# A change to a kernel

A Trainium2 kernel in raw Bass. Each change is traced through the code before it is run; then its result is given, and at the end why.

## The inputs

From the reference program:

~~~python
D_MODEL = 1024
BATCH = 1
SEQ = 256
DEPTH = 4
CTX_LEN = 256
GRID_W = 64
N_MIXERS = 3
WIDTH = D_MODEL
POOL_WINDOWS = (2, 4, 8, 16)
N_POOL_GROUPS = 4
POOL_GROUP = WIDTH // N_POOL_GROUPS
HEAD_DIM = 64
N_HEADS = WIDTH // HEAD_DIM
WIN_ROWS_MAX = 8
WIN_COLS = 16
CONV_WIDTH = 3
EPS = 1e-6
N_POOL_LAYERS = (DEPTH + 2) // 3
N_NA_LAYERS = (DEPTH + 1) // 3
N_CONV_LAYERS = DEPTH // 3
DEPTH_2 = 2
CHUNK = 64
D_HEAD = 64
QBLOCK = 128
ROPE_THETA = 10000.0
A_HEADS = 4
A_DV = 2 * D_HEAD
B_HEADS = 8
B_LOOKBACK = 8
B_BAND = (B_LOOKBACK + 1) * CHUNK
B_MAX_REL = 256
B_REL_SIZE = CHUNK + B_MAX_REL
C_HEADS = 4
C_DV = 2 * D_HEAD
N_BRANCH = 3
D_FF = 2816
A_QK = A_HEADS * 2 * D_HEAD
A_V = A_HEADS * A_DV
B_QKV = B_HEADS * D_HEAD
C_QK = C_HEADS * D_HEAD
C_V = C_HEADS * C_DV
SPLITS = (A_QK, A_QK, A_V, B_QKV, B_QKV, B_QKV, C_QK, C_QK, C_V, C_V, N_BRANCH * D_MODEL)
IN_COLS = sum(SPLITS)
_drawn_inputs = setup_inputs
def setup_inputs(seed=0):
    out = dict(first_inputs(seed))
    for name, value in second_inputs(seed + 1).items():
        if name != "x":
            out[name + "_2"] = value
    return out
def setup_inputs(seed=0):
    import zlib
    import numpy as np
    out = dict(_drawn_inputs(seed))
    spreads = {}
    factors = {'norm_g': 2.746,
     'na_rpb': 8.0,
     'conv_db': 8.0,
     'ffn1_norm_2': 3.905,
     'a_q_norm_2': 7.157,
     'a_k_norm_2': 6.998,
     'a_lambda_k1_2': 3.426,
     'a_subln_2': 13.165,
     'b_q_norm_2': 8.0,
     'b_k_norm_2': 8.0,
     'c_out_norm_2': 6.845,
     'ffn2_norm_2': 3.981,
     'b_rel_bias_2': 3.465}
    for name, (base, spread) in spreads.items():
        noise = np.random.default_rng([zlib.crc32(name.encode()), seed]).standard_normal(out[name].shape)
        drawn = base * np.exp(spread * noise) if base else spread * noise
        out[name] = __import__('jax').numpy.asarray(drawn.astype(out[name].dtype))
    for name, factor in factors.items():
        out[name] = (out[name] * factor).astype(out[name].dtype)
    return out
~~~

## The kernel

This version passes the check below. Parts that the changes do not touch are left out, as marked.

~~~python
from contextlib import ExitStack
import concourse.bass as bass
from concourse import mybir
F32 = mybir.dt.float32
F32R = mybir.dt.float32r
ALU = mybir.AluOpType
ACT = mybir.ActivationFunctionType
AX = mybir.AxisListType
P = 128
D = 1024
SEQ = 256
NT = SEQ // P
KC = D // P
EPS = 1e-6
DEPTH = 4
HD = 64
GRID_W = 64
NA_HEADS = 16
RPB_C = 31
RPB_HEAD = 15 * RPB_C
LAYERS = 2
FF = 2816
FFB = 352
IN_COLS = 7680
REL_HEAD = 320
# ... lines 26 to 33 stand in the diff
ADA_ORDER = (0, 2, 1, 3) + tuple(range(4, DEPTH * ADA_COLS))
# ... lines 35 to 38 left out
C_COND, C_FFN1, C_MIX, C_FFN2, C_PSCALE, C_DW, C_DB, C_ADAB, C_NORMG = 0, 16, 32, 48, 64, 80, 104, 112, 208
NCOL = 240
# ... lines 41 to 62 left out
PLAN = [("p0_in", 16, 4), ("p0_grp", 2, 2), ("p0_out", 8, 2), ("na_in", 32, 8), ("na_out", 8, 2),
        ("cv_in", 32, 8), ("cv_out", 8, 2), ("p3_in", 16, 4), ("p3_grp", 2, 2), ("p3_out", 8, 2)]
# ... lines 65 to 67 left out
G0, B0, GN = {}, {}, {}
_g = _b = 0
for _name, _ng, _nb in PLAN:
    G0[_name], B0[_name], GN[_name] = _g, _b, _ng
    _g, _b = _g + _ng, _b + _nb
GROUPS = _g
def group_size(g):
    return 2 * FFB if any(G0[s] <= g < G0[s] + GN[s] for s in G0 if s[:4] in ("f1_i", "f2_i")) else SLOT
SIZES = [group_size(g) for g in range(GROUPS)]
# ... lines 77 to 82 left out
        self.sem, self.name, self.n, self.marks = sem, name, 0, marks
    def one(self, what):
        self.n += 1
        self.marks[self.name, what] = self.n
        return 1
    def count(self, what):
        return self.marks.get((self.name, what), 1)
def on(base, step, i):
    return base if i is None else i * step + base
def free(ap, dims, at=0):
    return bass.AP(ap.tensor, ap.offset + at, [list(ap.ap[0])] + [list(d) for d in dims])
def program(nc, I, out, marks):
    na_rows = nc.dram_tensor("na_rows", (GRID_W, NA_ROW), F32, kind="Internal").ap()
    rel_rows = nc.dram_tensor("rel_rows", (LAYERS, P, REL_PITCH), F32, kind="Internal").ap()
    with ExitStack() as ctx:
        def sb(name, shape, dt=F32):
# ... lines 99 to 107 stand in the diff
        x_res = sb("x_res", [P, NT, D])
        proj = sb("proj", [P, NT * IN_COLS])
        bias = sb("bias", [P, 3072])
        qt = sb("qt", [P, 24, SEQ])
        pt = sb("pt", [P, 2048])
        ident = sb("ident", [P, P])
        diag_mask = sb("diag_mask", [P, 2 * P])
        na_mask = sb("na_mask", [P, SEQ])
        cols = sb("cols", [P, NCOL])
# ... lines 117 to 124 left out
        stat = sb("stat", [P, 64])
        rstat = sb("rstat", [P, 64])
# ... lines 127 to 130 left out
        xt_lo.append(nc.alloc_sbuf_tensor_at("xt_lo_ctx", [P, KC, SEQ], F32R, offset=where + KC * SEQ * 4))
# ... lines 132 to 138 stand in the diff
        hi_done = sem("hi_done")
        lo_done = sem("lo_done")
        group_used = sem("group_used")
        acc_free = [sem("acc_free0"), sem("acc_free1")]
# ... lines 143 to 150 left out
        pe_done, act_done, dve_done = sem("pe_done"), sem("act_done"), sem("dve_done")
        pe_s, act_s, dve_s = (Signal(x, n, marks) for x, n in ((pe_done, "pe"), (act_done, "act"), (dve_done, "dve")))
        def reads(b, i=None):
            return on(b // 2 + 2, 1, i)
# ... lines 155 to 174 left out
        def na_rows_of(u, dims, at=0):
            where, o = ((full, 0), (full, 1024), (proj, CTX_RES))[u % 3]
# ... lines 177 to 184 stand in the diff
        def plain_rope(half=None):
# ... lines 186 to 189 left out
        def end_of(stage):
            return G0[stage] + GN[stage] - 1
        def pj(col, n, width, t=None, at=0, p0=0, p1=P):
            base = proj[p0:p1, 0:1]
            if t is None:
                return free(base, [[width, NT], [1, n]], at + col)
            return free(base, [[1, n]], at + t * width + col)
        block = ctx.enter_context(nc.Block())
        @block.sync
        def _(sp):
# ... lines 200 to 208 stand in the diff
            def ada_weights(a):
# ... lines 210 to 217 left out
            def load_bias(hp):
                for h, t, rq in ((h, t, rq) for h in range(2) for t in range(NT) for rq in range(2)):
                    src = bass.AP(na_rows.tensor, (2 * hp + h) * RPB_HEAD + (7 - 2 * t - rq) * RPB_C + 15,
                                  [[NA_ROW - 1, GRID_W], [RPB_C, 4], [1, GRID_W]])
                    sp.dma_start(free(bias[64 * rq:64 * rq + 64, 0:1], [[64, 4], [1, GRID_W]],
                                      (hp % 2) * 1024 + h * 512 + t * 256), src).then_inc(bias_in[hp % 2], 16)
            def narrow(w, blocks, nw, stage=None, prev=None, order=None):
# ... lines 225 to 230 left out
                if stage:
                    for g in range(4 * blocks):
                        b, c = order[g // 4] if order else g // 4, (g % 4) * 2
                        send(v[:, c:c + 2, b * nw:(b + 1) * nw], [[nw, 2], [1, nw]])
                        if stage == "p0_in" and g == 1:
                            sp.dma_start(free(proj[:, 0:1], [[D, NT], [1, D]], CTX_RES),
                                         I["ctx"].rearrange("a (t p) d -> p (a t) d", p=P)).then_inc(ctx_in, 16)
# ... lines 238 to 244 stand in the diff
                                load_bias(1)
# ... lines 246 to 290 left out
            sp.wait_ge(param_in, 16 * PARAMS)
            ada_weights(1)
# ... lines 293 to 305 stand in the diff
            for l in range(LAYERS):
# ... lines 307 to 323 left out
                ffn_weights(I["ffn2_w_gate_2"][l], I["ffn2_w_up_2"][l], I["ffn2_w_down_2"][l])
# ... lines 325 to 347 stand in the diff
                    pool.wait_ge(const_in, 64)
# ... lines 349 to 354 left out
            while g < GROUPS:
                size, n = SIZES[g], 1
# ... lines 357 to 367 left out
        def _(act):
            parts = [0]
            def split(n, i=None):
                for _ in range(n):
                    s = parts[0]
# ... lines 373 to 382 stand in the diff
                act.dma_start(dst, src).then_inc(s, 16)
# ... lines 384 to 395 left out
            def rms(key, t, src):
                act.activation(free(proj[:, 0:1], [[1, D]], t * D), src, ACT.Square,
                               accum_out=stat[:, t:t + 1]).then_inc(act_done, act_s.one(("ss", key, t)))
                act.wait_ge(act_done, act_s.count(("ss", key, t)))
                act.activation(rstat[:, t:t + 1], stat[:, t:t + 1], ACT.Sqrt, bias=eps[:],
# ... lines 401 to 447 stand in the diff
                    if last is not None:
                        act.wait_ge(group_used, last + 1)
# ... lines 450 to 458 left out
            def gate_rows(key, streams):
                for s in range(streams):
                    for nb in range(2):
                        act.wait_ge(pe_done, pe_s.count(("gate", key, s, nb)))
                        o = s * 1024 + nb * 512
                        act.activation(pt[:, o:o + 512], ps[:, 4 + 2 * s + nb, :], ACT.Copy).then_inc(act_done, act_s.one(("gate", key, s, nb)))
# ... lines 465 to 471 stand in the diff
# ... lines 472 to 479 left out
                for s in range(streams):
                    for k in range(4):
                        act.wait_ge(pe_done, pe_s.count(("tp", name + "z", s, k)))
                        act.wait_ge(group_used, end_of(name + "_grp") + 1)
                        for c in range(2):
                            f = 2 * k + c
                            last = act.activation(xt_hi[s][:, f, :], ps[:, 4 + k, c * SEQ:(c + 1) * SEQ], ACT.Copy,
                                                  scale=cols[:, C_PSCALE + 8 * j + f:C_PSCALE + 8 * j + f + 1])
# ... lines 488 to 700 left out
                high_of_tile("p0", t, half=0)
# ... lines 702 to 704 left out
            for t in range(NT, 2 * NT):
                high_of_tile("p0", t, half=0)
# ... lines 707 to 712 stand in the diff
# ... lines 713 to 725 left out
            load(free(bias[:, 0:1], [[1, 2048]]), I["bands"], table_in)
# ... lines 727 to 750 stand in the diff
            held, turned = {}, set()
            def read_out(bank):
                if bank in held:
                    reader, what = held.pop(bank)
                    pe.wait_ge(reader.sem, reader.count(what))
# ... lines 756 to 760 left out
            def bank_of(b, t):
# ... lines 762 to 768 stand in the diff
                    for c in range(2):
                        m = 2 * k + c
                        p0 = (m % 4) * 32
# ... lines 772 to 779 left out
# ... lines 780 to 803 stand in the diff
                            last = mm3(ps[:, bank_of(b, t), 0:nw], t, 2 * k + c, w_hi[:, s, c * nw:(c + 1) * nw],
                                       w_lo[:, s, c * nw:(c + 1) * nw], k == 0 and c == 0, k == 3 and c == 1)
                        if t == len(tiles) - 1:
                            last.then_inc(group_used, 1)
            def one_block(b, g, nw, tiles, i=None, ada={}, after=None, ctx_key=None):
# ... lines 809 to 811 left out
                for k in range(4):
# ... lines 813 to 819 left out
                    for t in tiles:
# ... lines 821 to 827 left out
                        for c in range(2):
                            last = mm3(ps[:, bank_of(b, t), 0:nw], t, 2 * k + c, w_hi[:, s, c * nw:(c + 1) * nw],
                                       w_lo[:, s, c * nw:(c + 1) * nw], k == 0 and c == 0, k == 3 and c == 1)
# ... lines 831 to 842 stand in the diff
                    if t < 2 or k % 2 == 0:
                        pe.wait_ge(dve_done, dve_s.count(("xt", "p0", t, k if t < 2 else k // 2)))
                    for c in range(2):
                        last = mm3(ps[:, bank_of(0, t), :], t, 2 * k + c, w_hi[:, s, c * 512:(c + 1) * 512],
                                   w_lo[:, s, c * 512:(c + 1) * 512], k == 0 and c == 0, k == 3 and c == 1)
                    if t == 2 * NT - 1:
                        last.then_inc(group_used, 1)
# ... lines 850 to 868 left out
# ... lines 869 to 883 stand in the diff
                after = [max(ada[j].values(), default=None) for j in range(n)]
# ... lines 885 to 891 stand in the diff
                one_block(b + 1, g + 4, nw, tiles, ada=ada[1])
# ... lines 893 to 901 left out
            def wide(stage, key, chunks, tiles=(0, 1), slot0=0, tail=0, then=None):
# ... lines 903 to 905 left out
                for k in range(chunks - tail):
# ... lines 907 to 914 left out
                    last.then_inc(group_used, 1)
                if tail:
# ... lines 917 to 941 stand in the diff
                read_out(bank)
# ... lines 943 to 1033 left out
            def na_values(u):
# ... lines 1035 to 1047 left out
                last.then_inc(pe_done, pe_s.one(("na_out", u)))
# ... lines 1049 to 1062 stand in the diff
                    if t == 1:
                        last.then_inc(group_used, 1)
                pe.wait_ge(ada_read, max(ADA_AT["na_in"].values()) + 1)
# ... lines 1066 to 1166 left out
                last_chunks(stage, key, 18, 22, (0, 1), lambda k: k % 8, after)
# ... lines 1168 to 1174 stand in the diff
                    s = weights(g + 4 * n + k)
# ... lines 1176 to 1319 left out
        def _(dve):
# ... lines 1321 to 1325 left out
            dve.tensor_copy(cols[:], ps[:, 4, 0:NCOL]).then_inc(dve_done, dve_s.one("cols"))
# ... lines 1327 to 1352 left out
            def first_gains(half):
# ... lines 1354 to 1360 left out
            def stream(t):
                return x_res[:, t, :] if t < NT else free(proj[:, 0:1], [[1, D]], CTX_RES + (t - NT) * D)
            def normed(key, t):
                dve.wait_ge(act_done, act_s.count(("rms", key, t)))
                dve.reciprocal(rstat[:, t:t + 1], rstat[:, t:t + 1]).then_inc(dve_done, dve_s.one(("rinv", key, t)))
# ... lines 1366 to 1382 stand in the diff
                low_of_tile(key, t, some[-1], n)
# ... lines 1384 to 1391 stand in the diff
                                             xt_hi[s][:, 2 * k:2 * k + 2, :].bitcast(F32), ALU.subtract).then_inc(dve_done, dve_s.one(("xt", key, s, k)))
            def fulls(key, s, make):
# ... lines 1394 to 1397 left out
                        low_of_full(key, s, k - 1)
# ... lines 1399 to 1406 stand in the diff
                    dve.tensor_tensor(xt_lo[s][:, slot0 + 2 * k:slot0 + 2 * k + 2, :], ps[:, 4 + (k + first) % 4, :].rearrange(
                        "p (c n) -> p c n", c=2), xt_hi[s][:, slot0 + 2 * k:slot0 + 2 * k + 2, :].bitcast(F32), ALU.subtract).then_inc(dve_done, dve_s.one(("xt", key, s, k)))
            def low_of_qk(key, k, scale):
                dve.wait_ge(act_done, act_s.count(("qk_hi", key, k)))
                dve.scalar_tensor_tensor(out=qk_lo_pair(k), in0=ps[:, NA_TURN_BANK[k], :].rearrange("p (c n) -> p c n", c=2),
                                         scalar=scale, in1=qk_hi[:, 2 * k:2 * k + 2, :].bitcast(F32), op0=ALU.mult,
                                         op1=ALU.subtract).then_inc(dve_done, dve_s.one(("qk_lo", key, k)))
            def pair_of(b, s=0):
                k = 4 * s + 2 * (b % 2)
# ... lines 1416 to 1474 stand in the diff
# ... lines 1475 to 1846 left out
            scaled_tile("p0", 0, *modulated(0), half=0)
            scaled_tile("p0", 1, *modulated(0), half=0)
# ... lines 1849 to 1852 left out
            scaled_tile("p0", 2, *modulated(0), half=0)
            scaled_tile("p0", 3, *modulated(0), half=0)
# ... lines 1855 to 1858 left out
                scaled_tile("p0", t, *modulated(0), half=1)
# ... lines 1860 to 1866 left out
# ... lines 1867 to 1876 stand in the diff
                dve.wait_ge(final_gain_in, 16)
# ... lines 1878 to 1896 stand in the diff
# ... lines 1897 to 1939 left out
~~~

## The check

Each version is built for the chip and then run in the instruction-level simulator with its race detector on. The run must end, and the outputs must be finite and agree with the reference within bounds. A version can fail by a data race, a semaphore race, a deadlock, NaN or inf, wrong values, a read of memory that it has not written, or a refusal by the build. The simulator fills memory that was never written with NaN and refuses most reads of bytes that still belong to an earlier tile.

## Change 1, to the kernel above

~~~diff
--- before.py
+++ after.py
@@ -26,8 +26,7 @@
 REL_ROW = 8 * REL_HEAD
 MASKED = -1.0e30
 LAM_INIT = (0.8 - 0.6, 0.8 - 0.6 * 0.7408182206817179)
-RAW_SLOTS = 8
-SPLIT_SLOTS = 4
+SLOTS = 8
 SLOT = 1024
 ADA_COLS = 6
 ADA_FIRST = 4
@@ -99,9 +98,9 @@
             return ctx.enter_context(nc.sbuf_tensor(name, shape, dt))
         def sem(name):
             return ctx.enter_context(nc.semaphore(name))
-        raw = sb("raw", [P, RAW_SLOTS, SLOT])
-        w_hi = sb("w_hi", [P, SPLIT_SLOTS, SLOT], F32R)
-        w_lo = sb("w_lo", [P, SPLIT_SLOTS, SLOT], F32R)
+        raw = sb("raw", [P, SLOTS, SLOT])
+        w_hi = sb("w_hi", [P, SLOTS, SLOT], F32R)
+        w_lo = nc.alloc_sbuf_tensor_at("w_lo", [P, SLOTS, SLOT], F32R, offset=nc.lookup_mloc(raw).addr)
         xt_hi = [sb("xt_hi", [P, KC, SEQ], F32R)]
         xt_lo = [sb("xt_lo", [P, KC, SEQ], F32R)]
         full = sb("full", [P, 2048])
@@ -132,7 +131,7 @@
         qk_hi = nc.alloc_sbuf_tensor_at("qk_hi", [P, 24, SEQ], F32R, offset=where)
         proj_r = nc.alloc_sbuf_tensor_at("proj_r", [P, NT * IN_COLS], F32R, offset=nc.lookup_mloc(proj).addr)
         ps = ctx.enter_context(nc.psum_tensor("ps", [P, 8, 512], F32))
-        raw_in = [sem(f"raw_in{s}") for s in range(RAW_SLOTS)]
+        raw_in = [sem(f"raw_in{s}") for s in range(SLOTS)]
         ada_in = [[sem(f"ada_in{u}{k}") for k in range(4)] for u in range(2)]
         ada_used, ada_copied, ada_turned, ada_summed, ada_read = (
             sem(x) for x in ("ada_used", "ada_copied", "ada_turned", "ada_summed", "ada_read"))
@@ -177,8 +176,26 @@
             return free(where[:, 0:1], dims, o + at)
         def mix_rows_of(i, dims, c=0, at=0):
             return free(full[:, 0:1], dims, (i % 2) * 768 + c * 384 + at)
-        def p0_bank(t, half):
-            return 6 + t % 2 if half else 4 + t
+        def turn_bank(key, t, u):
+            if key == "p0":
+                return ((4, 5, 6, 7), (6, 7, 2, 3), (6, 6), (7, 7))[t][u]
+            return 4 + u + (2 if t == 3 else 0)
+        def units_of(t):
+            return 4 if t < 2 else 2
+        def units_of_half(t, half):
+            return range(units_of(t) // 2 * half, units_of(t) // 2 * (half + 1))
+        def stage_before(stage):
+            return PLAN[[p[0] for p in PLAN].index(stage) - 1][0]
+        def sum_made(engine, stage, t, nb):
+            if t == 1 and nb == 1:
+                engine.wait_ge(group_used, end_of(stage) + 1)
+            else:
+                engine.wait_ge(pe_done, pe_s.count(("sum", stage, t, nb)))
+        def x_made(engine, stage, t, nb):
+            if t == 1:
+                engine.wait_ge(acc_free[(B0[stage] + nb) % 2], reads(B0[stage] + nb))
+            else:
+                engine.wait_ge(dve_done, dve_s.count(("x", stage, t, nb)))
         def head_rope(m, half=None):
             at, n = ((0, HD) if half is None else (NT * HD + half * 32, 32))
             return free(qt[:, 0:1, 0:1], [[HD, NT], [0, 8], [1, n]], 20 * SEQ + m * 256 + at)
@@ -200,9 +217,9 @@
             sent = [0]
             def send(src, dst_shape, i=None):
                 g = sent[0]
-                slot, prev = g % RAW_SLOTS, g - RAW_SLOTS
+                slot, prev = g % SLOTS, g - SLOTS
                 if prev >= 0:
-                    sp.wait_ge(lo_done, on(prev + 1, 8, i))
+                    sp.wait_ge(group_used, on(prev + 1, 8, i))
                 dst = free(raw[:, slot, 0:1], dst_shape)
                 sp.dma_start(dst, src).then_inc(raw_in[slot], 16)
                 sent[0] += 1
@@ -238,7 +255,8 @@
                             ada_weights(2)
                             ada_weights(3)
                         if g == 7 and prev:
-                            sp.wait_ge(dve_done, dve_s.count(("x", prev, 1)))
+                            for nb in range(2):
+                                x_made(sp, prev, 1, nb)
                             if prev == "p0_out":
                                 sp.wait_ge(scratch_in, 16 * (1 + 2 * LAYERS))
                                 load_bias(0)
@@ -293,13 +311,10 @@
             pool_weights(0, "p0_in")
             narrow(I["na_w_in"][0], 8, 512, "na_in", "p0_out", NA_ORDER)
             for j in range(8):
-                if j >= 4:
-                    sp.wait_ge(dve_done, dve_s.count(("na_l", 2 * j - 7)))
-                    load_bias(j - 2)
+                if j < 6:
+                    sp.wait_ge(dve_done, dve_s.count(("na_l", 2 * j + 1)))
+                    load_bias(j + 2)
                 send(I["na_w_out"][0][j * P:(j + 1) * P, :], [[1, D]])
-            for hp in range(6, NA_HEADS // 2):
-                sp.wait_ge(dve_done, dve_s.count(("na_l", 2 * hp - 3)))
-                load_bias(hp)
             narrow(I["conv_w_in"][0], 8, 512, "cv_in", "na_out")
             wide(I["conv_w_out"][0], 8)
             pool_weights(1)
@@ -325,23 +340,25 @@
             assert sent[0] == GROUPS
             tile_rows = out.rearrange("a (t p) d -> p (a t) d", p=P)
             last_sum = f"f2_down{LAYERS - 1}"
-            sp.wait_ge(dve_done, dve_s.count(("x", last_sum, 0)))
+            for nb in range(2):
+                x_made(sp, last_sum, 0, nb)
             sp.dma_start(tile_rows[:, 0], x_res[:, 0]).then_inc(out_done, 16)
-            for b in (B0[last_sum], B0[last_sum] + 1):
-                sp.wait_ge(acc_free[b % 2], reads(b))
+            for nb in range(2):
+                x_made(sp, last_sum, 1, nb)
             sp.dma_start(tile_rows[:, 1], x_res[:, 1]).then_inc(out_done, 16)
             sp.wait_ge(out_done, 32)
         @block.gpsimd
         def _(pool):
             def low(g, size, i=None):
                 pool.wait_ge(hi_done, on(g + 1, 8, i))
-                s = g % SPLIT_SLOTS
-                pool.tensor_tensor(w_lo[:, s, 0:size], raw[:, g % RAW_SLOTS, 0:size], w_hi[:, s, 0:size].bitcast(F32),
+                s = g % SLOTS
+                pool.tensor_tensor(w_lo[:, s, 0:size], raw[:, s, 0:size], w_hi[:, s, 0:size].bitcast(F32),
                                    ALU.subtract).then_inc(lo_done, 1)
             def masked(hp):
                 pool.wait_ge(bias_in[hp % 2], 128 * (hp // 2 + 1))
                 both = free(bias[:, 0:1], [[SEQ, 4], [1, SEQ]], (hp % 2) * 1024)
                 pool.tensor_tensor(both, both, free(na_mask[:, 0:1], [[0, 4], [1, SEQ]]), ALU.add).then_inc(bias_masked, 1)
+            pool.wait_ge(dve_done, dve_s.count(("first_gains", 0, 1)))
             first = G0["na_in"] + 24
             for g in range(G0["f1_in0"]):
                 if g == first:
@@ -373,10 +390,8 @@
                     g = s
                     if g >= GROUPS:
                         return
-                    act.wait_ge(raw_in[g % RAW_SLOTS], on(16 * (g // RAW_SLOTS + 1), 16, i))
-                    if s >= SPLIT_SLOTS:
-                        act.wait_ge(group_used, on(g - SPLIT_SLOTS + 1, 8, i))
-                    act.activation(w_hi[:, s % SPLIT_SLOTS, 0:SIZES[g]], raw[:, g % RAW_SLOTS, 0:SIZES[g]],
+                    act.wait_ge(raw_in[g % SLOTS], on(16 * (g // SLOTS + 1), 16, i))
+                    act.activation(w_hi[:, g % SLOTS, 0:SIZES[g]], raw[:, g % SLOTS, 0:SIZES[g]],
                                    ACT.Copy).then_inc(hi_done, 1)
                     parts[0] += 1
             def load(dst, src, s):
@@ -401,47 +416,55 @@
                                scale=1.0 / D).then_inc(act_done, act_s.one(("rms", key, t)))
             def stream(t):
                 return x_res[:, t, :] if t < NT else free(proj[:, 0:1], [[1, D]], CTX_RES + (t - NT) * D)
+            def rms_halves(key, prev, t):
+                for nb in range(2):
+                    x_made(act, prev, t, nb)
+                    act.activation(free(proj[:, 0:1], [[1, 512]], t * D + nb * 512), stream(t)[:, nb * 512:(nb + 1) * 512], ACT.Square,
+                                   accum_out=stat[:, 2 * t + nb:2 * t + nb + 1]).then_inc(act_done, act_s.one(("ss", key, t, nb)))
+                act.wait_ge(act_done, act_s.count(("ss", key, t, 1)))
+                act.wait_ge(dve_done, dve_s.count(("ssb", key, t)))
+                act.activation(rstat[:, t:t + 1], stat[:, 2 * t + 1:2 * t + 2], ACT.Sqrt, bias=stat[:, 8 + t:9 + t],
+                               scale=1.0 / D).then_inc(act_done, act_s.one(("rms", key, t)))
+            def tile_free(prev, t):
+                if prev is not None:
+                    sum_made(act, prev, t, 1)
             def high_of_tile(key, t, prev=None, half=None):
-                units = 4 if t < 2 else 2
-                n = KC // units
-                for u in range(units) if half is None else range(units // 2 * half, units // 2 * (half + 1)):
+                n = KC // units_of(t)
+                for u in range(units_of(t)) if half is None else units_of_half(t, half):
                     act.wait_ge(dve_done, dve_s.count(("full", key, t, u)))
-                    if prev is not None:
-                        if t == 1:
-                            act.wait_ge(group_used, end_of(prev) + 1)
-                        else:
-                            act.wait_ge(pe_done, pe_s.count(("sum", prev, t)))
+                    tile_free(prev, t)
                     act.activation(xt_hi[t // 2][:, u * n:(u + 1) * n, (t % 2) * P:(t % 2 + 1) * P],
-                                   free(full[:, 0:1], [[P, n], [1, P]], (t % 2) * 1024 + u * n * P),
+                                   ps[:, turn_bank(key, t, u), 0:n * P].rearrange("p (c n) -> p c n", c=n),
                                    ACT.Copy).then_inc(act_done, act_s.one(("xhi", key, t, u)))
+            def high_of_normed(key, t, prev, gain):
+                for u in range(4):
+                    act.wait_ge(pe_done, pe_s.count(("tp", key, t, u)))
+                    tile_free(prev, t)
+                    for f in (2 * u, 2 * u + 1):
+                        last = act.activation(xt_hi[0][:, f, t * P:(t + 1) * P], ps[:, turn_bank(key, t, u), (f % 2) * P:(f % 2 + 1) * P],
+                                              ACT.Copy, scale=cols[:, gain + f:gain + f + 1])
+                    last.then_inc(act_done, act_s.one(("xhi", key, t, u)))
             def after_gated(key, prev, tiles, k):
                 load_sqrt(k)
+                split(3)
                 for t in (2, 3, 0)[-(tiles - 1):]:
-                    act.wait_ge(dve_done, dve_s.count(("x", prev, t)))
-                    rms(key, t, stream(t))
-                split(3)
-                high_of_tile(key, 0, prev, half=0)
+                    rms_halves(key, prev, t)
                 split(1)
-                act.wait_ge(dve_done, dve_s.count(("x", prev, 1)))
-                rms(key, 1, stream(1))
-                high_of_tile(key, 0, prev, half=1)
+                high_of_tile(key, 0, prev)
+                rms_halves(key, prev, 1)
                 high_of_tile(key, 1, prev)
                 if tiles > NT:
                     split(4)
                 for t in range(NT, tiles):
                     high_of_tile(key, t, prev)
-            def after_half(key, prev, k):
+            def after_half(key, prev, k, gain):
                 load_sqrt(k)
-                act.wait_ge(dve_done, dve_s.count(("x", prev, 0)))
-                rms(key, 0, stream(0))
                 split(3)
-                high_of_tile(key, 0, prev, half=0)
+                rms_halves(key, prev, 0)
                 split(1)
-                for b in (B0[prev], B0[prev] + 1):
-                    act.wait_ge(acc_free[b % 2], reads(b))
-                rms(key, 1, stream(1))
-                high_of_tile(key, 0, prev, half=1)
-                high_of_tile(key, 1, prev)
+                high_of_normed(key, 0, prev, gain)
+                rms_halves(key, prev, 1)
+                high_of_normed(key, 1, prev, gain)
             def high_of_full(key, s, n=4, last=None):
                 for k in range(n):
                     act.wait_ge(dve_done, dve_s.count(("full", key, s, k)))
@@ -465,7 +488,7 @@
             def pool_layer(name, j, streams):
                 g, b = G0[name + "_in"], B0[name + "_in"]
                 for n in range(4):
-                    split(4)
+                    split(4 if n or streams == 1 else 2)
                     if n >= 2:
                         act.wait_ge(group_used, g + 4 * n + 3 + 1)
                         for s in range(streams):
@@ -707,6 +730,8 @@
             split(2)
             for t in range(2 * NT):
                 high_of_tile("p0", t, half=1)
+                if t in (1, 2):
+                    split(1)
             load(free(bias[:, 0:1], [[1, 2048]]), I["bands"], const_in)
             load(diag_mask[:], I["diag_mask"], const_in)
             load(na_mask[:], I["na_mask"], const_in)
@@ -727,24 +752,26 @@
             load(free(qt[:, 0:1, 0:1], [[1, D]]), bass.AP(I["final_g"].tensor, 0, [[0, P], [1, D]]), final_gain_in)
             pool_layer("p3", 1, 1)
             load_sqrt(3)
+            split(3)
             for t in range(NT):
-                if t:
-                    split(4)
-                act.wait_ge(dve_done, dve_s.count(("x", "p3_out", t)))
+                for nb in range(2):
+                    x_made(act, "p3_out", t, nb)
                 rms("fin", t, stream(t))
                 if t:
-                    high_of_tile("f10", 0, "p3_out")
+                    high_of_normed("f10", 0, "p3_out", C_FFN1)
                 act.wait_ge(dve_done, dve_s.count(("x_final", t)))
                 rms("f10", t, stream(t))
-            high_of_tile("f10", 1, "p3_out")
+                if t == 0:
+                    split(1)
+            high_of_normed("f10", 1, "p3_out", C_FFN1)
             for l in range(LAYERS):
                 prev = f"f2_down{l - 1}" if l else "p3_out"
                 if l:
-                    after_half(f"f1{l}", prev, 4)
+                    after_half(f"f1{l}", prev, 4, C_FFN1 + 8 * l)
                 ffn("f1", l)
-                after_half(f"mix{l}", f"f1_down{l}", 5 + 2 * l)
+                after_half(f"mix{l}", f"f1_down{l}", 5 + 2 * l, C_MIX + 8 * l)
                 mix(l)
-                after_half(f"f2{l}", f"mix_out{l}", 6 + 2 * l)
+                after_half(f"f2{l}", f"mix_out{l}", 6 + 2 * l, C_FFN2 + 8 * l)
                 ffn("f2", l)
         @block.tensor
         def _(pe):
@@ -762,7 +789,7 @@
                 return 2 * (b % 2) + t % 2 + 4 * (t // 2)
             def weights(g, i=None):
                 pe.wait_ge(lo_done, on(g + 1, 8, i))
-                return g % SPLIT_SLOTS
+                return g % SLOTS
             def ada_products(a, bank):
                 for k in range(4):
                     pe.wait_ge(ada_in[ada_place(a)][k], ada_loads(a))
@@ -780,24 +807,26 @@
             def turn_tile(key, t):
                 turned.add((key, t))
                 pe.wait_ge(dve_done, dve_s.count(("xn", key, t)))
-                for k in range(2):
-                    bank = 4 + (2 * t + k) % 4
+                turn_units(key, t, range(units_of(t)))
+            def turn_units(key, t, some):
+                n = KC // units_of(t)
+                for u in some:
+                    bank = turn_bank(key, t, u)
                     read_out(bank)
-                    for c in range(4):
-                        last = pe.transpose(ps[:, bank, c * P:(c + 1) * P], pj(t * D + (4 * k + c) * P, P, D, t=0), ident[:])
-                    last.then_inc(pe_done, pe_s.one(("tp", key, t, k)))
-                    held[bank] = (dve_s, ("full", key, t, 2 * k + 1 if t < 2 else k))
-            def first_block(b, g, nw, tiles, key):
+                    for c in range(n):
+                        last = pe.transpose(ps[:, bank, c * P:(c + 1) * P], pj(t * D + (n * u + c) * P, P, D, t=0), ident[:])
+                    last.then_inc(pe_done, pe_s.one(("tp", key, t, u)))
+                    held[bank] = (dve_s, ("xt", key, t, u))
+            def first_block(stage, nw, key, tiles=(0, 1)):
+                b, g, prev = B0[stage], G0[stage], stage_before(stage)
                 if (key, 0) not in turned:
                     turn_tile(key, 0)
-                pe.wait_ge(acc_free[(b - 2) % 2], reads(b - 2))
                 for t in tiles:
-                    if t >= 2:
-                        read_out(bank_of(b, t))
+                    x_made(pe, prev, t, 0)
                     for k in range(4):
                         if k == (2 if t or len(tiles) > NT else 3) and t + 1 < len(tiles) and (key, t + 1) not in turned:
                             turn_tile(key, t + 1)
-                        s = weights(g + k) if t == 0 else (g + k) % SPLIT_SLOTS
+                        s = weights(g + k) if t == 0 else (g + k) % SLOTS
                         if t < 2 or k % 2 == 0:
                             pe.wait_ge(dve_done, dve_s.count(("xt", key, t, k if t < 2 else k // 2)))
                         for c in range(2):
@@ -831,12 +860,7 @@
                     last.then_inc(group_used, 1)
             def turn_half(t, half):
                 pe.wait_ge(dve_done, dve_s.count(("xn", "p0", t)))
-                bank = p0_bank(t, half)
-                read_out(bank)
-                for c in range(4):
-                    last = pe.transpose(ps[:, bank, c * P:(c + 1) * P], pj(t * D + (4 * half + c) * P, P, D, t=0), ident[:])
-                last.then_inc(pe_done, pe_s.one(("tp", "p0", t, half)))
-                held[bank] = (dve_s, ("full", "p0", t, 2 * half + 1 if t < 2 else half))
+                turn_units("p0", t, units_of_half(t, half))
             def start():
                 def part(t, k):
                     s = weights(k) if t == 0 else k
@@ -869,15 +893,17 @@
                 read_out(bank_of(0, 3))
                 part(3, 0)
                 ada_turn(3, 3)
+                part(3, 1)
                 turn_half(0, 1)
-                part(3, 1)
+                pe.wait_ge(ada_read, ADA_FIRST)
                 turn_half(1, 1)
                 for t in range(2 * NT):
                     part(t, 2)
+                    part(t, 3)
                     if t < NT:
                         turn_half(t + 2, 1)
-                    part(t, 3)
-                pe.wait_ge(ada_read, ADA_FIRST)
+                read_out(2)
+                read_out(3)
             def blocks(stage, n, nw, key, tiles=(0, 1)):
                 g, b = G0[stage], B0[stage]
                 ada = [ada_of(stage, j) for j in range(n)]
@@ -885,7 +911,7 @@
                 if stage == "p0_in":
                     start()
                 else:
-                    first_block(b, g, nw, tiles, key)
+                    first_block(stage, nw, key, tiles)
                 if len(tiles) > 2:
                     for bank in range(4, 8):
                         read_out(bank)
@@ -917,25 +943,26 @@
                     last_chunks(stage, key, chunks - tail, chunks, tiles, lambda k: slot0 + k, then)
             def last_chunks(stage, key, k0, k1, tiles, place, then):
                 g, b = G0[stage], B0[stage]
+                turn_at = k0 + (1 if stage[0] in "fm" else 2)
                 for t in tiles:
-                    for k in range(k0, k1):
-                        s = (g + k) % SPLIT_SLOTS
-                        if then and t == tiles[-1] and k == k1 - 1:
-                            if len(tiles) > 2:
-                                pe.wait_ge(dve_done, dve_s.count(("sums_read", stage, 3)))
-                            turn_tile(then, 0)
-                        if t == tiles[0]:
-                            pe.wait_ge(lo_done, g + k + 1)
-                            if k % 2 == 0:
-                                for st in range(len(tiles) // 2):
-                                    pe.wait_ge(dve_done, dve_s.count(("xt", key, st, k // 2)))
-                        for nb in range(2):
+                    for nb in range(2):
+                        for k in range(k0, k1):
+                            s = (g + k) % SLOTS
+                            if then and t == tiles[-1] and nb == 1 and k == turn_at:
+                                if len(tiles) > 2:
+                                    x_made(pe, stage, 3, 1)
+                                turn_tile(then, 0)
+                            if t == tiles[0] and nb == 0:
+                                pe.wait_ge(lo_done, g + k + 1)
+                                if k % 2 == 0:
+                                    for st in range(len(tiles) // 2):
+                                        pe.wait_ge(dve_done, dve_s.count(("xt", key, st, k // 2)))
                             last = mm3(ps[:, bank_of(b + nb, t), :], t, place(k), w_hi[:, s, nb * 512:(nb + 1) * 512],
                                        w_lo[:, s, nb * 512:(nb + 1) * 512], False, k == k1 - 1)
-                        if t == tiles[-1]:
-                            last.then_inc(group_used, 1)
-                        elif k == k1 - 1:
-                            last.then_inc(pe_done, pe_s.one(("sum", stage, t)))
+                            if t == tiles[-1] and nb == 1:
+                                last.then_inc(group_used, 1)
+                        if t != tiles[-1] or nb == 0:
+                            last.then_inc(pe_done, pe_s.one(("sum", stage, t, nb)))
             def turn(key, s, k, src, reader, first=0, bank=None):
                 if bank is None:
                     bank = 4 + (k + first) % 4
@@ -1049,14 +1076,14 @@
                 held[bank] = (dve_s, ("na_o", u))
             def na_layer():
                 g, b = G0["na_in"], B0["na_in"]
-                first_block(b, g, 512, (0, 1), "na")
+                first_block("na_in", 512, "na")
                 for t in (2, 3):
                     turn_tile("na", t)
                 for j in range(1, 5):
                     one_block(b + j, g + 4 * j, 512, (0, 1, 2, 3), ada=ada_of("na_in", j),
                               after=max(ada_of("na_in", j - 1).values(), default=None), ctx_key="na" if j == 1 else None)
                 def part(n, k, t, bank):
-                    s = (g + 4 * n + k) % SPLIT_SLOTS
+                    s = (g + 4 * n + k) % SLOTS
                     for c in range(2):
                         last = mm3(ps[:, bank, :], t, 2 * k + c, w_hi[:, s, c * 512:(c + 1) * 512],
                                    w_lo[:, s, c * 512:(c + 1) * 512], k == 0 and c == 0, k == 3 and c == 1)
@@ -1168,7 +1195,7 @@
             def mix(l):
                 stage = f"mix_in{l}"
                 g, b = G0[stage], B0[stage]
-                first_block(b, g, 512, (0, 1), f"mix{l}")
+                first_block(stage, 512, f"mix{l}")
                 def group(n, k):
                     if k == 0:
                         pe.wait_ge(acc_free[(b + n - 2) % 2], reads(b + n - 2))
@@ -1366,17 +1393,18 @@
                 dve.wait_ge(dve_done, dve_s.count(("rinv", key, t)))
                 dve.tensor_scalar(pj(t * D, D, D, t=0), stream(t), rstat[:, t:t + 1], None,
                                   ALU.mult).then_inc(dve_done, dve_s.one(("xn", key, t)))
-            def scaled_tile(key, t, scale, shift=None, half=None):
-                units = 4 if t < 2 else 2
-                n = KC // units
-                some = range(units) if half is None else range(units // 2 * half, units // 2 * (half + 1))
+            def sum_of_squares(key, t):
+                dve.wait_ge(act_done, act_s.count(("ss", key, t, 0)))
+                dve.tensor_scalar(stat[:, 8 + t:9 + t], stat[:, 2 * t:2 * t + 1], 1.0 / D, EPS, ALU.mult,
+                                  ALU.add).then_inc(dve_done, dve_s.one(("ssb", key, t)))
+            def scaled_tile(key, t, scale, shift, half=None):
+                n = KC // units_of(t)
+                some = range(units_of(t)) if half is None else units_of_half(t, half)
                 for u in some:
-                    dve.wait_ge(pe_done, pe_s.count(("tp", key, t, u * n // 4)))
+                    dve.wait_ge(pe_done, pe_s.count(("tp", key, t, u)))
                     for f in range(u * n, (u + 1) * n):
-                        last = dve.tensor_scalar(full[:, (t % 2) * 1024 + f * P:(t % 2) * 1024 + (f + 1) * P],
-                                                 ps[:, p0_bank(t, half) if key == "p0" else 4 + (2 * t + f // 4) % 4,
-                                                    (f % 4) * P:(f % 4 + 1) * P], scale(t // 2, f),
-                                                 shift(t // 2, f) if shift else None, ALU.mult, ALU.add if shift else ALU.bypass)
+                        v = ps[:, turn_bank(key, t, u), (f % n) * P:(f % n + 1) * P]
+                        last = dve.tensor_scalar(v, v, scale(t // 2, f), shift(t // 2, f), ALU.mult, ALU.add)
                     last.then_inc(dve_done, dve_s.one(("full", key, t, u)))
                     if u != some[0]:
                         low_of_tile(key, t, u - 1, n)
@@ -1384,8 +1412,17 @@
             def low_of_tile(key, t, u, n):
                 dve.wait_ge(act_done, act_s.count(("xhi", key, t, u)))
                 at = (slice(None), slice(u * n, (u + 1) * n), slice((t % 2) * P, (t % 2 + 1) * P))
-                dve.tensor_tensor(xt_lo[t // 2][at], free(full[:, 0:1], [[P, n], [1, P]], (t % 2) * 1024 + u * n * P),
+                dve.tensor_tensor(xt_lo[t // 2][at], ps[:, turn_bank(key, t, u), 0:n * P].rearrange("p (c n) -> p c n", c=n),
                                   xt_hi[t // 2][at].bitcast(F32), ALU.subtract).then_inc(dve_done, dve_s.one(("xt", key, t, u)))
+            def low_of_normed(key, t, gain):
+                for u in range(4):
+                    dve.wait_ge(act_done, act_s.count(("xhi", key, t, u)))
+                    for f in (2 * u, 2 * u + 1):
+                        last = dve.scalar_tensor_tensor(
+                            out=xt_lo[0][:, f, t * P:(t + 1) * P], in0=ps[:, turn_bank(key, t, u), (f % 2) * P:(f % 2 + 1) * P],
+                            scalar=cols[:, gain + f:gain + f + 1], in1=xt_hi[0][:, f, t * P:(t + 1) * P].bitcast(F32),
+                            op0=ALU.mult, op1=ALU.subtract)
+                    last.then_inc(dve_done, dve_s.one(("xt", key, t, u)))
             def low_of_full(key, s, k):
                 dve.wait_ge(act_done, act_s.count(("xhi", key, s, k)))
                 dve.tensor_tensor(xt_lo[s][:, 2 * k:2 * k + 2, :], free(full[:, 0:1], [[256, 2], [1, 256]], k * 512),
@@ -1399,8 +1436,6 @@
                 low_of_full(key, s, 3)
             def modulated(l):
                 return (lambda s, f: gains[:, l, s, f:f + 1]), (lambda s, f: mods[:, 24 * l + f, s:s + 1])
-            def gain_columns(c0):
-                return (lambda s, f: cols[:, c0 + f:c0 + f + 1]),
             def low_of_psum(key, s, n, slot0=0, first=0):
                 for k in range(n):
                     dve.wait_ge(act_done, act_s.count(("xhi", key, s, k)))
@@ -1416,59 +1451,57 @@
                 return ps[:, k:k + 2, :]
             def bank_of(b, t):
                 return 2 * (b % 2) + t % 2 + 4 * (t // 2)
-            def gated_sum(stage, key, t):
-                b = B0[stage]
+            def gated_sum(stage, key, t, nb):
+                sum_made(dve, stage, t, nb)
+                if t in (0, 2) and nb == 0:
+                    dve.wait_ge(act_done, act_s.count(("gate", key, t // 2, 1)))
+                v = ps[:, bank_of(B0[stage] + nb, t), :]
+                o = (t // 2) * 1024 + nb * 512
+                dve.tensor_tensor(v, v, pt[:, o:o + 512], ALU.mult).then_inc(dve_done, dve_s.one(("gated", stage, t, nb)))
+                dve.wait_ge(dve_done, dve_s.count(("gated", stage, t, nb)))
+                r = stream(t)[:, nb * 512:(nb + 1) * 512]
+                last = dve.tensor_tensor(r, v, r, ALU.add)
                 if t == 1:
-                    dve.wait_ge(group_used, end_of(stage) + 1)
+                    last.then_inc(acc_free[(B0[stage] + nb) % 2], 1)
                 else:
-                    dve.wait_ge(pe_done, pe_s.count(("sum", stage, t)))
-                if t in (0, 2):
-                    dve.wait_ge(act_done, act_s.count(("gate", key, t // 2, 1)))
-                for nb in range(2):
-                    last = dve.tensor_tensor(free(proj[:, 0:1], [[1, 512]], 4096 + t * D + nb * 512), ps[:, bank_of(b + nb, t), :],
-                                             pt[:, (t // 2) * 1024 + nb * 512:(t // 2) * 1024 + nb * 512 + 512], ALU.mult)
-                    if t == 1:
-                        last.then_inc(acc_free[(b + nb) % 2], 1)
-                if t != 1:
-                    last.then_inc(dve_done, dve_s.one(("sums_read", stage, t)))
-                    dve.wait_ge(dve_done, dve_s.count(("sums_read", stage, t)))
+                    last.then_inc(dve_done, dve_s.one(("x", stage, t, nb)))
+            def half_sum(stage, t, nb, factor):
+                sum_made(dve, stage, t, nb)
+                r = x_res[:, t, nb * 512:(nb + 1) * 512]
+                last = dve.scalar_tensor_tensor(out=r, in0=ps[:, bank_of(B0[stage] + nb, t), :], scalar=factor, in1=r, op0=ALU.mult,
+                                                op1=ALU.add)
+                if t == 1:
+                    last.then_inc(acc_free[(B0[stage] + nb) % 2], 1)
                 else:
-                    dve.wait_ge(acc_free[b % 2], reads(b))
-                    dve.wait_ge(acc_free[(b + 1) % 2], reads(b + 1))
-                dve.tensor_tensor(stream(t), stream(t), free(proj[:, 0:1], [[1, D]], 4096 + t * D),
-                                  ALU.add).then_inc(dve_done, dve_s.one(("x", stage, t)))
-            def half_sum(stage, t, factor):
-                if t:
-                    dve.wait_ge(group_used, end_of(stage) + 1)
-                else:
-                    dve.wait_ge(pe_done, pe_s.count(("sum", stage, t)))
-                for nb in range(2):
-                    b = B0[stage] + nb
-                    r = x_res[:, t, nb * 512:(nb + 1) * 512]
-                    last = dve.scalar_tensor_tensor(out=r, in0=ps[:, bank_of(b, t), :], scalar=factor, in1=r, op0=ALU.mult,
-                                                    op1=ALU.add)
-                    if t:
-                        last.then_inc(acc_free[b % 2], 1)
-                if t == 0:
-                    last.then_inc(dve_done, dve_s.one(("x", stage, t)))
+                    last.then_inc(dve_done, dve_s.one(("x", stage, t, nb)))
             def after_gated(key, prev, gate, tiles, how):
                 for t in (2, 3, 0)[-(tiles - 1):]:
-                    gated_sum(prev, gate, t)
+                    gated_sum(prev, gate, t, 0)
+                    gated_sum(prev, gate, t, 1)
+                    sum_of_squares(key, t)
+                    x_made(dve, prev, t, 1)
                     normed(key, t)
-                scaled_tile(key, 0, *how, half=0)
-                gated_sum(prev, gate, 1)
-                scaled_tile(key, 0, *how, half=1)
+                gated_sum(prev, gate, 1, 0)
+                scaled_tile(key, 0, *how)
+                gated_sum(prev, gate, 1, 1)
+                sum_of_squares(key, 1)
+                x_made(dve, prev, 1, 1)
                 normed(key, 1)
                 for t in range(1, tiles):
                     scaled_tile(key, t, *how)
-            def after_half(key, prev, factor, how):
-                half_sum(prev, 0, factor)
+            def after_half(key, prev, factor, gain):
+                half_sum(prev, 0, 0, factor)
+                half_sum(prev, 0, 1, factor)
+                sum_of_squares(key, 0)
+                x_made(dve, prev, 0, 1)
                 normed(key, 0)
-                scaled_tile(key, 0, *how, half=0)
-                half_sum(prev, 1, factor)
-                scaled_tile(key, 0, *how, half=1)
+                half_sum(prev, 1, 0, factor)
+                low_of_normed(key, 0, gain)
+                half_sum(prev, 1, 1, factor)
+                sum_of_squares(key, 1)
+                x_made(dve, prev, 1, 1)
                 normed(key, 1)
-                scaled_tile(key, 1, *how)
+                low_of_normed(key, 1, gain)
             def pool_layer(name, l, j, streams):
                 g, b = G0[name + "_in"], B0[name + "_in"]
                 for n in range(4):
@@ -1867,10 +1900,7 @@
             layer_gains(3)
             after_gated("p3", "cv_out", "cv", 2, modulated(3))
             pool_layer("p3", 3, 1, 1)
-            for t in range(NT):
-                gated_sum("p3_out", "p3", t)
-                if t:
-                    scaled_tile("f10", 0, *gain_columns(C_FFN1))
+            def final_norm(t):
                 dve.wait_ge(act_done, act_s.count(("rms", "fin", t)))
                 dve.reciprocal(rstat[:, t:t + 1], rstat[:, t:t + 1]).then_inc(dve_done, dve_s.one(("fin_r", t)))
                 dve.wait_ge(dve_done, dve_s.count(("fin_r", t)))
@@ -1878,19 +1908,27 @@
                 dve.scalar_tensor_tensor(out=x_res[:, t, :], in0=x_res[:, t, :], scalar=rstat[:, t:t + 1],
                                          in1=free(qt[:, 0:1, 0:1], [[1, D]]),
                                          op0=ALU.mult, op1=ALU.mult).then_inc(dve_done, dve_s.one(("x_final", t)))
-                normed("f10", t)
-            scaled_tile("f10", 1, *gain_columns(C_FFN1))
+            for nb in range(2):
+                gated_sum("p3_out", "p3", 0, nb)
+            final_norm(0)
+            normed("f10", 0)
+            for nb in range(2):
+                gated_sum("p3_out", "p3", 1, nb)
+            low_of_normed("f10", 0, C_FFN1)
+            final_norm(1)
+            normed("f10", 1)
+            low_of_normed("f10", 1, C_FFN1)
             for l in range(LAYERS):
-                how = gain_columns(C_FFN1 + 8 * l)
                 if l:
-                    after_half(f"f1{l}", f"f2_down{l - 1}", 0.5, how)
+                    after_half(f"f1{l}", f"f2_down{l - 1}", 0.5, C_FFN1 + 8 * l)
                 ffn("f1", l)
-                after_half(f"mix{l}", f"f1_down{l}", 0.5, gain_columns(C_MIX + 8 * l))
+                after_half(f"mix{l}", f"f1_down{l}", 0.5, C_MIX + 8 * l)
                 mix(l)
-                after_half(f"f2{l}", f"mix_out{l}", 1.0, gain_columns(C_FFN2 + 8 * l))
+                after_half(f"f2{l}", f"mix_out{l}", 1.0, C_FFN2 + 8 * l)
                 ffn("f2", l)
             for t in range(NT):
-                half_sum(f"f2_down{LAYERS - 1}", t, 0.5)
+                for nb in range(2):
+                    half_sum(f"f2_down{LAYERS - 1}", t, nb, 0.5)
 PARAMS = 11
 USED = ("x", "c", "ctx", "c_ctx", "norm_g", "ada_w", "ada_b", "pool_w_in", "pool_w_grp", "pool_scale", "pool_w_out", "na_w_in",
         "na_rpb", "na_w_out", "conv_w_in", "conv_dw", "conv_db", "conv_w_out", "final_g", "ffn1_norm_2", "ffn1_w_gate_2",
~~~

### Trace

1. The diff, in order.
 - `SLOTS = 8` replaces 8 raw and 4 split slots. `w_lo` is placed on `raw`'s address.
 - `turn_bank`, `units_of`, `sum_made` and `x_made` are new.
 - SP: `send` waits on `group_used`, the bias loads are reordered, and output waits go through `x_made`.
 - Pool: `low` works in place and waits once on `first_gains`.
 - ACT: `split` loses its `group_used` wait. `rms_halves` and `high_of_normed` are new, and splits move.
 - PE: turns go per unit. `first_block` takes a stage, `start` is reordered, and `last_chunks` loops nb outside k.
 - DVE: scaling and gating are done in place in PSUM; `sum_of_squares` and `low_of_normed` are new.

2. Space. Before: raw 8·1024·4 = 32 KiB, `w_hi` 16, `w_lo` 16, total 64 KiB. After: raw 32, `w_hi` 32, `w_lo` aliased, total 64. No growth.

3. Can the alias lose data? Group 0: the DMA fills raw[0], ACT writes w_hi[0], Pool computes `w_lo[s] = raw[s] - w_hi[s]` elementwise at equal addresses, and PE reads both after `lo_done`. Group 8 reuses slot 0: `sp.wait_ge(group_used, 1)` holds its DMA until PE is done with group 0. ACT waits `raw_in[0] >= 32` before rewriting w_hi[0], and that DMA was issued only after `group_used >= 1`. So the deleted ACT wait survives through the DMA. Each slot has its own semaphore with one load in flight, as the Trainium skill's DMA page asks. Middle group 13: slot 5, `group_used >= 6`.

4. Can SP and ACT deadlock on the longer hold? In `after_half`, let e be the previous stage's last group. `split(3)` takes e+1..e+3, and e+3 needs `group_used >= e-4`, which means group e-5 done. `split(1)` takes e+4 and needs group e-4. With the printed FFN tail 18..22 the tail groups are e-3..e, so neither needs a tail group. The old code asked for later groups. This suspicion fails.

5. `last_chunks`. For t=1, nb=0 all k run without an increment, and `("sum", stage, 1, 0)` is signalled. For nb=1 each k increments `group_used`. A slot is released only after its last product. Turning `then` tile 0 at nb=1 waits for `xn`. DVE reaches `normed(key, 0)` after sums (0,0) and (0,1), both already signalled. DVE then does `half_sum(1,0)`, already signalled, and `low_of_normed(key,0)`, which needs turns and ACT copies only. `half_sum(1,1)` waits for the group end afterwards. No cycle. If a tail were too short for `turn_at`, `first_block` still turns the tile through `(key, 0) not in turned`.

6. Does `high_of_normed` overwrite operands in use? Tile 0 writes columns 0..127 of `xt_hi[0]` after `sum_made(act, prev, 0, 1)`. PE then reads only columns 128..255 for t=1. Tile 1 waits `group_used` at the end. `low_of_normed` waits `xhi`, so it follows the same gate.

7. PSUM turn banks. Ordinary keys use banks 4..7 for t=0,1, then 4,5 and 6,7. A next turn goes through `read_out(bank)`, now holding `("xt", key, t, u)`, the last DVE read. ACT reads after `full` or `tp`, DVE's low part after `xhi`. The engines take turns in each bank, as the skill's bank-collision rule demands.

8. Accumulator reuse in `first_block`. `x_made(pe, prev, 0, 0)` covers the prior stage's bank for t=0, and `acc_free` covers t=1. For na_in, b and B0[p0_out]=b-2 have equal parity, so these are the same banks. Gating in place reads and writes that bank before signalling x, so the signal comes last.

9. `start`. Half 0 turns use banks 4,5 / 6,7 / 6 / 7. Then `turn_half(0,1)` takes 6,7 after `xt` of tiles 2 and 3. `turn_half(1,1)` takes 2,3 after `ada_read >= 4`, which was moved ahead for that purpose. Block 1 would accumulate into 2,3, and `read_out(2)`, `read_out(3)` at the end release them. part(0,2), part(0,3) need only turn(0,1). part(2,2) needs turn(2,1), issued after part(0,3). The order closes. Lines 850 to 868 are left out.

10. Pool's new wait on `("first_gains", 0, 1)`: do gains depend on weight groups? `part(0,0)` needs `xt`, which needs `modulated(0)` gains, so gains already preceded any group product. The lines that mark this key are left out.

11. Norm arithmetic. DVE forms `ss0/D + EPS` in stat[8+t]; ACT forms sqrt(`ss1/D` + that). The sum is right. Columns are 2t+nb ≤ 7 and 8..11. ACT waits `ssb` before reading, and DVE waits `ss,0` before forming it. `normed` follows `rms`, which followed both Square writes into the same proj region. Row gain moves into ACT's `scale=` and DVE's scalar, the same product in both, so hi+lo equals x·gain.

12. Operand legality. `tensor_tensor(v, v, pt)` has one PSUM input; `(r, v, r)` one; `low_of_normed` one; `low_of_tile` one. All PSUM writes are fp32. The DVE in-place chain waits on `gated`. Pool touches only SBUF.

13. Neighbourhood attention. SP now waits `na_l 2j+1`, loads bias j+2, then sends w_out j, with j=0 waiting on na_l 1 and j=5 on na_l 11. Could ACT or Pool need w_out 0..3 before those heads finish? The splits and masks in that layer are left out. Pool's `first = G0["na_in"] + 24` suggests masks interleaved with the last eight na_in groups. Each `load_bias(hp)` still waits the head that frees its half: bias 2 after na_l 1, bias 7 after na_l 11. No printed line makes a cycle.

14. Final stage. DVE: gated 0, final_norm 0, normed f10 0, gated 1, low f10 0, final_norm 1. ACT: fin 0, f10 0, split, fin 1, high f10 0, f10 1. The orders match. SP's output waits cover both halves through `x_made`.

15. Weighing. No printed line yields a fault. The riskiest new access is the raw DMA over `w_lo`, closed by `sp.wait_ge(group_used, on(prev + 1, 8, i))`. The residual risk is a deadlock in the attention layer's unseen order. The forecast is a pass.

Verdict before the run: it passes the check (chance of passing: 70 in 100).

### Result

The version passed the check. It also gave the right result on a Trainium2 chip.

## Why change 1 passed

A near version failed with a data race:

~~~text
PsumBankConflict: PSUM bank conflict (core 0): Activation READ(ps) and the earlier DVE WRITE(ps) both use PSUM bank 4, partitions 0-31, and nothing orders them: the earlier instruction is DVE instruction #20 and engine Activation is only synchronized with DVE instructions through #18.
[cut]
~~~

From that version to this one (the hunks that bear on the fault; one other is left out):

~~~diff
--- before.py
+++ after.py
@@ -177,10 +177,12 @@
         def mix_rows_of(i, dims, c=0, at=0):
             return free(full[:, 0:1], dims, (i % 2) * 768 + c * 384 + at)
-        def turn_bank(key, t, half):
+        def turn_bank(key, t, u):
             if key == "p0":
-                return 6 + t % 2 if half else 4 + t
-            return 4 + (2 * t + half) % 4
+                return ((4, 5, 6, 7), (6, 7, 2, 3), (6, 6), (7, 7))[t][u]
+            return 4 + u + (2 if t == 3 else 0)
         def units_of(t):
             return 4 if t < 2 else 2
+        def units_of_half(t, half):
+            return range(units_of(t) // 2 * half, units_of(t) // 2 * (half + 1))
         def stage_before(stage):
             return PLAN[[p[0] for p in PLAN].index(stage) - 1][0]
@@ -431,19 +430,17 @@
                     sum_made(act, prev, t, 1)
             def high_of_tile(key, t, prev=None, half=None):
-                units = units_of(t)
-                n = KC // units
-                for u in range(units) if half is None else range(units // 2 * half, units // 2 * (half + 1)):
+                n = KC // units_of(t)
+                for u in range(units_of(t)) if half is None else units_of_half(t, half):
                     act.wait_ge(dve_done, dve_s.count(("full", key, t, u)))
                     tile_free(prev, t)
-                    o = (u * n % 4) * P
                     act.activation(xt_hi[t // 2][:, u * n:(u + 1) * n, (t % 2) * P:(t % 2 + 1) * P],
-                                   ps[:, turn_bank(key, t, u * n // 4), o:o + n * P].rearrange("p (c n) -> p c n", c=n),
+                                   ps[:, turn_bank(key, t, u), 0:n * P].rearrange("p (c n) -> p c n", c=n),
                                    ACT.Copy).then_inc(act_done, act_s.one(("xhi", key, t, u)))
             def high_of_normed(key, t, prev, gain):
                 for u in range(4):
-                    act.wait_ge(pe_done, pe_s.count(("tp", key, t, u // 2)))
+                    act.wait_ge(pe_done, pe_s.count(("tp", key, t, u)))
                     tile_free(prev, t)
                     for f in (2 * u, 2 * u + 1):
-                        last = act.activation(xt_hi[0][:, f, t * P:(t + 1) * P], ps[:, turn_bank(key, t, f // 4), (f % 4) * P:(f % 4 + 1) * P],
+                        last = act.activation(xt_hi[0][:, f, t * P:(t + 1) * P], ps[:, turn_bank(key, t, u), (f % 2) * P:(f % 2 + 1) * P],
                                               ACT.Copy, scale=cols[:, gain + f:gain + f + 1])
                     last.then_inc(act_done, act_s.one(("xhi", key, t, u)))
@@ -811,11 +808,14 @@
                 turned.add((key, t))
                 pe.wait_ge(dve_done, dve_s.count(("xn", key, t)))
-                for k in range(2):
-                    bank = turn_bank(key, t, k)
+                turn_units(key, t, range(units_of(t)))
+            def turn_units(key, t, some):
+                n = KC // units_of(t)
+                for u in some:
+                    bank = turn_bank(key, t, u)
                     read_out(bank)
-                    for c in range(4):
-                        last = pe.transpose(ps[:, bank, c * P:(c + 1) * P], pj(t * D + (4 * k + c) * P, P, D, t=0), ident[:])
-                    last.then_inc(pe_done, pe_s.one(("tp", key, t, k)))
-                    held[bank] = (dve_s, ("xt", key, t, 2 * k + 1 if t < 2 else k))
+                    for c in range(n):
+                        last = pe.transpose(ps[:, bank, c * P:(c + 1) * P], pj(t * D + (n * u + c) * P, P, D, t=0), ident[:])
+                    last.then_inc(pe_done, pe_s.one(("tp", key, t, u)))
+                    held[bank] = (dve_s, ("xt", key, t, u))
             def first_block(stage, nw, key, tiles=(0, 1)):
                 b, g, prev = B0[stage], G0[stage], stage_before(stage)
@@ -861,10 +861,5 @@
             def turn_half(t, half):
                 pe.wait_ge(dve_done, dve_s.count(("xn", "p0", t)))
-                bank = turn_bank("p0", t, half)
-                read_out(bank)
-                for c in range(4):
-                    last = pe.transpose(ps[:, bank, c * P:(c + 1) * P], pj(t * D + (4 * half + c) * P, P, D, t=0), ident[:])
-                last.then_inc(pe_done, pe_s.one(("tp", "p0", t, half)))
-                held[bank] = (dve_s, ("xt", "p0", t, 2 * half + 1 if t < 2 else half))
+                turn_units("p0", t, units_of_half(t, half))
             def start():
                 def part(t, k):
@@ -899,13 +894,15 @@
                 part(3, 0)
                 ada_turn(3, 3)
+                part(3, 1)
                 turn_half(0, 1)
-                part(3, 1)
+                pe.wait_ge(ada_read, ADA_FIRST)
                 turn_half(1, 1)
                 for t in range(2 * NT):
                     part(t, 2)
+                    part(t, 3)
                     if t < NT:
                         turn_half(t + 2, 1)
-                    part(t, 3)
-                pe.wait_ge(ada_read, ADA_FIRST)
+                read_out(2)
+                read_out(3)
             def blocks(stage, n, nw, key, tiles=(0, 1)):
                 g, b = G0[stage], B0[stage]
@@ -1402,12 +1399,10 @@
                                   ALU.add).then_inc(dve_done, dve_s.one(("ssb", key, t)))
             def scaled_tile(key, t, scale, shift, half=None):
-                units = units_of(t)
-                n = KC // units
-                some = range(units) if half is None else range(units // 2 * half, units // 2 * (half + 1))
+                n = KC // units_of(t)
+                some = range(units_of(t)) if half is None else units_of_half(t, half)
                 for u in some:
-                    h = u * n // 4
-                    dve.wait_ge(pe_done, pe_s.count(("tp", key, t, h)))
+                    dve.wait_ge(pe_done, pe_s.count(("tp", key, t, u)))
                     for f in range(u * n, (u + 1) * n):
-                        v = ps[:, turn_bank(key, t, h), (f % 4) * P:(f % 4 + 1) * P]
+                        v = ps[:, turn_bank(key, t, u), (f % n) * P:(f % n + 1) * P]
                         last = dve.tensor_scalar(v, v, scale(t // 2, f), shift(t // 2, f), ALU.mult, ALU.add)
                     last.then_inc(dve_done, dve_s.one(("full", key, t, u)))
@@ -1418,6 +1413,5 @@
                 dve.wait_ge(act_done, act_s.count(("xhi", key, t, u)))
                 at = (slice(None), slice(u * n, (u + 1) * n), slice((t % 2) * P, (t % 2 + 1) * P))
-                o = (u * n % 4) * P
-                dve.tensor_tensor(xt_lo[t // 2][at], ps[:, turn_bank(key, t, u * n // 4), o:o + n * P].rearrange("p (c n) -> p c n", c=n),
+                dve.tensor_tensor(xt_lo[t // 2][at], ps[:, turn_bank(key, t, u), 0:n * P].rearrange("p (c n) -> p c n", c=n),
                                   xt_hi[t // 2][at].bitcast(F32), ALU.subtract).then_inc(dve_done, dve_s.one(("xt", key, t, u)))
             def low_of_normed(key, t, gain):
@@ -1426,5 +1420,5 @@
                     for f in (2 * u, 2 * u + 1):
                         last = dve.scalar_tensor_tensor(
-                            out=xt_lo[0][:, f, t * P:(t + 1) * P], in0=ps[:, turn_bank(key, t, f // 4), (f % 4) * P:(f % 4 + 1) * P],
+                            out=xt_lo[0][:, f, t * P:(t + 1) * P], in0=ps[:, turn_bank(key, t, u), (f % 2) * P:(f % 2 + 1) * P],
                             scalar=cols[:, gain + f:gain + f + 1], in1=xt_hi[0][:, f, t * P:(t + 1) * P].bitcast(F32),
                             op0=ALU.mult, op1=ALU.subtract)
~~~

The fragile place is the in-place scaling. DVE writes a turn bank through `dve.tensor_scalar(v, v, ...)`, and ACT then reads it in `high_of_tile`. In `scaled_tile`, DVE writes unit u before it takes the low part of unit u-1. So nothing keeps unit u's write away from ACT's read of unit u-1.

In the near version, `return 6 + t % 2 if half else 4 + t` put units 0 and 1 of p0 tile 0 both in bank 4. ACT waited only for `("full", key, t, u)`. The message has ACT ordered through DVE #18 and the write at #20. This is likely the second scaling write of unit 1 against ACT's read of unit 0, two writes per unit.

The line that prevents it is `return ((4, 5, 6, 7), (6, 7, 2, 3), (6, 6), (7, 7))[t][u]`, with `4 + u + (2 if t == 3 else 0)` for other keys. Neighbouring units scaled in one pass now never share a bank. The pairs (6, 6) and (7, 7) are split by half, and `read_out(bank)` on `("xt", key, t, u)` separates them.

The message applies the bank rule. The Trainium skill's PSUM page says the same, counting two reads as a collision too. That also matters for `low_of_normed` against ACT's next unit. The borrowed banks 2 and 3 are guarded by the earlier `pe.wait_ge(ada_read, ADA_FIRST)` and by `read_out(2)`, `read_out(3)`.

The trace in hindsight. The forecast was right. Steps 7 and 9 carried the verdict on the real risk: they list banks 4..7 per unit, the p0 banks and the `read_out` holds. They do not say that DVE runs one unit ahead of ACT, which is why neighbouring units scaled in one pass need different banks. Step 15 named the `raw` and `w_lo` alias as riskiest; that is sound, but it is not what the near version's run exposes. Steps 9, 10 and 13 rested partly on left-out lines, and step 13's "suggests masks interleaved" was a guess. The pass settles the deadlock doubt in attention and the doubt about Pool's `first_gains` wait, for this program.

To carry over. When DVE begins to write in place in PSUM that ACT then reads, check by bank rather than by column whether DVE's next unit, issued before it waits for ACT, falls in the bank ACT is still reading.
